# A change to a kernel

A Trainium2 kernel in Tile. Each change is traced through the code before it is run; then its result is given, and at the end why.

## The inputs

From the reference program:

~~~python
D_MODEL = 1024
BATCH = 1
SEQ = 512
DEPTH = 1
CHUNK = 64
N_META = 16
Q_BLOCK = 128
D_MIX = D_MODEL
FOX_HEADS = 8
FOX_HEAD_DIM = 64
FOX_WIDTH = FOX_HEADS * FOX_HEAD_DIM
HG_HEADS = 4
HG_EXPAND = 128
HG_HEAD_V = (D_MIX - FOX_WIDTH) // HG_HEADS
HG_K = HG_HEADS * HG_EXPAND
HG_V = HG_HEADS * HG_HEAD_V
D_FF = -(-8 * D_MODEL // (3 * 256)) * 256
EPS = 1e-6
MASK_VALUE = -1e30
LOG_F_MIN = -30.0
IN_SIZES = (FOX_WIDTH, FOX_WIDTH, FOX_WIDTH, FOX_HEADS, HG_K, HG_K, HG_V, HG_V)
IN_COLS = sum(IN_SIZES)
DEPTH_2 = 2
GRID_W = 64
CTX_LEN = 256
N_MIXERS = 2
HEAD_DIM = 64
DA_HEADS = D_MODEL // (2 * HEAD_DIM)
NA_HEADS = D_MODEL // HEAD_DIM
NA_WIN_ROWS = 8
NA_WIN_COLS = 16
D_FF_2 = ((8 * D_MODEL + 3 * 256 - 1) // (3 * 256)) * 256
ROPE_THETA = 10000.0
_drawn_inputs = setup_inputs
def setup_inputs(seed=0):
    out = dict(first_inputs(seed))
    for name, value in second_inputs(seed + 1).items():
        if name != "x":
            out[name + "_2"] = value
    return out
def setup_inputs(seed=0):
    import zlib
    import numpy as np
    out = dict(_drawn_inputs(seed))
    spreads = {}
    factors = {'norm_mix_w': 3.626,
     'hgrn_norm_w': 6.253,
     'norm_ffn_w': 4.3,
     'norm_final_w': 2.773,
     'norm_mix_2': 6.58,
     'norm_ffn_2': 3.185,
     'da_lambda_q1_2': 4.394,
     'da_lambda_k1_2': 8.0,
     'da_subln_2': 5.378,
     'na_rpb_2': 56.538,
     'norm_final_2': 8.144}
    for name, (base, spread) in spreads.items():
        noise = np.random.default_rng([zlib.crc32(name.encode()), seed]).standard_normal(out[name].shape)
        drawn = base * np.exp(spread * noise) if base else spread * noise
        out[name] = __import__('jax').numpy.asarray(drawn.astype(out[name].dtype))
    for name, factor in factors.items():
        out[name] = (out[name] * factor).astype(out[name].dtype)
    return out
~~~

## The kernel

This version passes the check below. Parts that the changes do not touch are left out, as marked.

~~~python
from contextlib import ExitStack
import numpy as np
import concourse.bass as bass
import concourse.tile as tile
from concourse import mybir
F32 = mybir.dt.float32
F32R = mybir.dt.float32r
BF16 = mybir.dt.bfloat16
U8 = mybir.dt.uint8
I32 = mybir.dt.int32
AF = mybir.ActivationFunctionType
ALU = mybir.AluOpType
AX = mybir.AxisListType
PSUM = bass.MemoryType.PSUM
DRAM = bass.MemoryType.DRAM
D = 1024
KT = D // 128
T = 512
NT = T // 128
CTX = 256
NM = 16
TM = NM + T
# ... lines 23 to 31 left out
NAK = CTX + 5 * 128
ADA_DELAY = 3000
def f32(ap):
    return ap.bitcast(F32)
class Pool:
    def __init__(self, es, tc, name, bufs, space=None, **tags):
        kw = {} if space is None else {"space": space}
        self.others = {}
        self.p, self.bufs, self.tags = es.enter_context(tc.tile_pool(name=name, bufs=bufs, **kw)), bufs, tags
    def tile(self, shape, dt, tag=None, name=None):
        tag = tag or name
        if tag in self.others:
            return self.others[tag].tile(shape, dt, tag, name)
        return self.p.tile(shape, dt, tag=tag, name=name, bufs=self.tags.get(tag, self.bufs))
class Kern:
    def __init__(self, ctx, tc, a, o):
        self.ctx, self.tc, self.nc, self.a, self.o = ctx, tc, tc.nc, a, o
        self.dmaq = 0
        self.const = Pool(ctx, tc, "const", 1)
        self.dram = Pool(ctx, tc, "dram", 1, DRAM)
# ... lines 52 to 54 left out
        self.ps = Pool(ctx, tc, "ps", 1, PSUM, acc=2)
        self.pss = None
        ctx.callback(lambda: self.pss.close())
        self.tmp = Pool(ctx, tc, "tmp", 4)
# ... lines 59 to 64 left out
        self.ps.others = {t: p for t in tags}
# ... lines 66 to 69 left out
    def mm(self, out, lhsT, rhs, start, stop):
        self.nc.tensor.matmul(out, lhsT, rhs, start=start, stop=stop)
# ... lines 72 to 86 left out
    def split(self, hi, lo, src, scale=None):
        self.nc.scalar.copy(hi, src)
        self.nc.vector.tensor_tensor(out=lo, in0=src, in1=f32(hi), op=ALU.subtract)
# ... lines 90 to 99 left out
    def rstd_rows(self, psp, acc, n, count, ptag="t"):
        nc = self.nc
        nt = -(-n // 128)
        ps = psp.tile([128, 512], F32, tag=ptag, name="ps_ss")
# ... lines 104 to 157 left out
        for c0, c1 in spans:
# ... lines 159 to 175 left out
    def block1_mix(self):
# ... lines 177 to 179 left out
        psp = self.ps
        xh, xl = [self.xtile(f"xh{k}") for k in range(KT)], [self.xtile(f"xl{k}") for k in range(KT)]
        es = ExitStack()
# ... lines 183 to 192 left out
        full, lat = ((0, 264), (264, 528)), ((NM, TM),)
        proj = lambda i, spans: self.proj_c(psp, a["w_in_c"][i], xh, xl, spans)
        tiles = [(NM + 128 * i, 128) for i in range(NT)] + [(0, NM)]
# ... lines 196 to 198 left out
        self.of = [mp.tile([128, T], F32, name=f"of{k}") for k in range(KT)]
        vst = mp.tile([128, NT + 1, FOX_H, 2, 64], F32R, name="vst")
        ffl = mp.tile([128, NT + 1, 8], F32, name="ffl")
        es = ExitStack()
        bp = Pool(es, tc, "h1", 1)
        ring = Pool(es, tc, "h1r", 2)
# ... lines 205 to 222 left out
        for h in range(HG_H):
            lf = bp.tile([128, TM], F32, name=f"hlf{h}")
            k0 = bp.tile([128, TM], F32, name=f"hk{h}")
            for ps, c0, c1 in proj(h, full):
                nc.scalar.activation(out=lf[:, c0:c1], in_=ps, func=AF.Sigmoid)
                nc.scalar.activation(out=k0[:, c0:c1], in_=ps, func=AF.Sigmoid, scale=-1.0)
# ... lines 229 to 231 left out
            hk.append(k0)
            hlf.append(lf)
        def silu(i, scale):
            q = bp.tile([128, T], F32, name=f"hqg{i}")
            for ps, c0, c1 in proj(i, lat):
# ... lines 237 to 241 left out
        for h in range(HG_H):
# ... lines 243 to 245 left out
            b = bp.tile([128, TM], F32, name=f"hb{h}")
            nc.vector.tensor_tensor_scan(out=b, data0=scanm, data1=lf, initial=0.0, op0=ALU.mult, op1=ALU.add)
            hb.append(b)
        hv = bp.tile([128, NT + 1, 512], F32, name="hv")
        for c in range(2):
            for ti, tn, ps in self.proj_t(psp, a["w_in_t"][c], 256, xh, xl, tiles):
                nc.scalar.copy(hv[:tn, ti, 256 * c:256 * c + 256], ps[:tn, :256])
        env = dict(bp=bp, ring=ring, psp=psp, lmask=lmask)
# ... lines 254 to 257 left out
        for c in (1, 0):
            w = 256 + 8 * c
            for ti, tn, ps in self.proj_t(psp, a["w_in_f"] if c else a["w_in_t"][2], w, xh, xl, tiles):
                v = ps[:tn, 0:256].rearrange("p (g e d) -> p g e d", g=2, e=2)
                for e in range(2):
                    dst = vst[:tn, ti, 4 * c + e:4 * c + 4:2]
                    self.split(dst[:, :, e], dst[:, :, 1 - e], v[:, :, e])
                if c:
                    nc.vector.tensor_tensor(out=ffl[:tn, ti], in0=ps[:tn, 256:264], in1=bias_f[:tn], op=ALU.add)
        es.close()
        es = ExitStack()
        bp = Pool(es, tc, "f1", 1)
        ring = Pool(es, tc, "f1r", 2, None, qs=4, ks=4)
# ... lines 271 to 273 left out
        nc.scalar.activation(out=fe, in_=fe, func=AF.Ln, bias=1.0)
        nc.vector.scalar_tensor_tensor(out=ffl, in0=ffl, scalar=0.0, in1=fe, op0=ALU.min, op1=ALU.subtract)
        lfT = bp.tile([8, TM], F32, name="lfT")
        ps = psp.tile([128, 512], F32, tag="acc", name="ps_lf")
        for i in range(NT):
            nc.tensor.transpose(ps[:8, 128 * i:128 * i + 128], ffl[:, i], self.ident)
        nc.scalar.copy(lfT[:, NM:], ps[:8])
        ps = psp.tile([128, 512], F32, tag="acc", name="ps_lfm")
        nc.tensor.transpose(ps[:8, :NM], ffl[:NM, NT], self.ident[:NM, :NM])
        nc.scalar.copy(lfT[:, :NM], ps[:8, :NM])
        one8 = bp.tile([8, TM], F32, name="one8")
        nc.gpsimd.memset(one8, 1.0)
        cT = bp.tile([8, TM], F32, name="cT")
        nc.vector.tensor_tensor_scan(out=cT, data0=one8, data1=lfT, initial=0.0, op0=ALU.mult, op1=ALU.add)
        nc.vector.tensor_scalar(out=cT, in0=cT, scalar1=-8.0, scalar2=None, op0=ALU.mult)
        cD = self.dram.tile([8, TM], F32, name="cD")
# ... lines 290 to 293 left out
        env = dict(ring=ring, psp=psp, proj=proj, vst=vst, cD=cD, causalb=causalb, full=full, lat=lat)
        job = self.fox_proj(0, env)
        for p in range(4):
            self.fox_pair(job, env)
            if p < 3:
                job = self.fox_proj(p + 1, env)
                if p == 2:
                    for k in (4, 5, 6, 7, 0, 1, 2):
                        self.out_split(k)
        self.out_split(3)
        es.close()
        mes.close()
    def fox_proj(self, p, env):
        nc, ring = self.nc, env["ring"]
        qt = ring.tile([128, 2, T], F32R, tag="qt", name="qt")
        kt = ring.tile([128, 2, TM], F32R, tag="kt", name="kt")
        for ps, c0, c1 in env["proj"](12 + 2 * p, env["full"]):
# ... lines 311 to 333 stand in the diff
            pt = []
            for i in range(NT):
                nk = NM + 128 * (i + 1)
                off = NM * i + 64 * i * (i + 1)
                pi = pts[:, off:off + nk]
                pt.append(pi)
                cuts = (0, nk) if nk <= 512 else (0, 264, nk)
                mx = self.small.tile([128, 2], F32, tag="fmx", name="fmx")
# ... lines 342 to 350 stand in the diff
                                                   scalar=-3.0e38, op0=ALU.add, op1=ALU.max, accum_out=mx[:, j:j + 1])
                st = self.small.tile([128, 3], F32, tag="fst", name="fst")
                if len(cuts) == 3:
                    nc.vector.tensor_tensor(out=mx[:, 0:1], in0=mx[:, 0:1], in1=mx[:, 1:2], op=ALU.max)
                nc.vector.tensor_scalar(out=st[:, 0:1], in0=mx[:, 0:1], scalar1=-0.125, scalar2=None, op0=ALU.mult)
                nc.scalar.activation(out=pi, in_=pi, func=AF.Exp, scale=0.125, bias=st[:, 0:1], accum_out=st[:, 1:2])
                nc.vector.reciprocal(out=st[:, 2:3], in_=st[:, 1:2])
                nc.vector.tensor_scalar(out=pi, in0=pi, scalar1=st[:, 2:3], scalar2=None, op0=ALU.mult)
            po = psp.tile([128, 512], F32, tag="o", name="ps_o")
            for j in [NT] + list(range(NT)):
                r, c0, i0 = (NM, 0, 0) if j == NT else (128, NM + 128 * j, j)
                tp = psp.tile([128, 512], F32, tag="t", name="ps_t")
                for i in range(i0, NT):
                    nc.tensor.transpose(tp[:r, 128 * i:128 * i + 128], pt[i][:, c0:c0 + r], self.ident)
                ph = ring.tile([128, T], F32R, tag="ph", name="ph")
                pl = ring.tile([128, T], F32R, tag="pl", name="pl")
                s = slice(128 * i0, T)
                self.split(ph[:r, s], pl[:r, s], tp[:r, s])
                v = env["vst"][:r, j, h].rearrange("p u d -> p (u d)")
                self.mm(po[:, s], v, ph[:r, s], j == NT, False)
                self.mm(po[:, s], v, pl[:r, s], False, j == NT - 1)
            m, x = slice(64 * e, 64 * e + 64), slice(64 - 64 * e, 128 - 64 * e)
            nc.scalar.copy(oT[m], po[x])
            nc.vector.tensor_tensor(out=oT[m], in0=oT[m], in1=po[m], op=ALU.add)
    def out_split(self, k):
        self.mh[k], self.ml[k] = self.xtile(f"mh{k}", T), self.xtile(f"ml{k}", T)
        self.split(self.mh[k], self.ml[k], self.of[k])
    def hgrn_head(self, h, env, q, k, b, lf, hv, gate):
        nc = self.nc
        ring, psp, bp = env["ring"], env["psp"], env["bp"]
        vs = slice(128 * h, 128 * h + 128)
        blk = lambda t: t[:, NM:].rearrange("p (n t) -> p n t", t=128)
        bB, qB, kB = blk(b), q.rearrange("p (n t) -> p n t", t=128), blk(k)
        at = ring.tile([128, NT, 128], F32, tag="at", name="at")
        nc.gpsimd.memset(at, 0.0)
        off = 0
        for m in LEVELS:
# ... lines 388 to 401 left out
            for n in range(NT):
                self.mm(ps[:, 64 * n:64 * n + 64], kf[:, 128 * n:128 * n + 128], qf[:, 64 * n:64 * n + 64], True, True)
# ... lines 404 to 419 left out
        ps = psp.tile([128, 512], F32, tag="s", name="ps_a2")
        for n in range(NT):
            fl = lambda t: t[:, n].rearrange("p s u -> p (s u)")
            self.mm(ps[:, 128 * n:128 * n + 128], fl(ke), fl(qe), True, True)
        nc.vector.copy_predicated(out=at, mask=env["lmask"][:, off:off + 128][:, None, :].broadcast_to([128, NT, 128]),
                                  data=ps.rearrange("p (n t) -> p n t", t=128))
        kd = ring.tile([128, TM], F32, tag="kd", name="kd")
# ... lines 427 to 441 left out
        nc.scalar.copy(ktk[:, :384], tp[:, :384])
        nc.scalar.copy(ktk[:NM, 384:], tp[:NM, 384:])
        su = psp.tile([128, 512], F32, tag="t", name="ps_su")
        self.mm(su[:, 384:512], ktk[:NM, 384:512], hv[:NM, NT, vs], True, True)
        for n in range(NT - 1):
            self.mm(su[:, 128 * n:128 * n + 128], ktk[:, 128 * n:128 * n + 128], hv[:, n, vs], True, True)
        st = ring.tile([128, NT, 128], F32, tag="st", name="st")
# ... lines 449 to 457 left out
        oh = self.of[4 + h]
# ... lines 459 to 482 left out
        for part, kt in enumerate(FPARTS):
# ... lines 484 to 518 left out
    def block1_ffn(self):
        nc, a, tc = self.nc, self.a, self.tc
        es = ExitStack()
        psp = self.ps
# ... lines 523 to 534 left out
    def block_seam(self, psp, s):
# ... lines 536 to 539 left out
        for k in range(KT):
# ... lines 541 to 544 left out
            else:
                new = self.tmp.tile([128, T], F32, tag="t", name="sqa2")
                nc.vector.tensor_tensor(out=new, in0=acc2, in1=sq, op=ALU.add)
                acc2 = new
        ps = psp.tile([128, 512], F32, tag="t", name="ps_ss")
        for i in range(NT):
            self.mm(ps[:, i:i + 1], acc[:, 128 * i:128 * i + 128], self.ones[:, 0:1], True, True)
            self.mm(ps[:, 4 + i:5 + i], acc2[:, 128 * i:128 * i + 128], self.ones[:, 0:1], True, True)
# ... lines 553 to 561 left out
        for q in (1, 0):
            for i in range(NT):
                self.mm(pb[q][:, 128 * i:128 * i + 128], r[:, q, i:i + 1].broadcast_to([128, 128]), self.ident, True, True)
# ... lines 565 to 570 left out
        for k in range(KT):
            t = self.tmp.tile([128, T], F32, tag="t", name="nt")
            nc.vector.tensor_tensor(out=perm(t), in0=nat(s["h"][k]), in1=nat(pb[1]), op=ALU.mult)
            xh, xl = self.xtile(f"lh{k}", T), self.xtile(f"ll{k}", T)
            nc.scalar.activation(out=xh, in_=t, func=AF.Identity, scale=wl[:, k:k + 1], bias=sh[:, k:k + 1])
            nc.vector.tensor_scalar(out=t, in0=t, scalar1=wl[:, k:k + 1], scalar2=sh[:, k:k + 1], op0=ALU.mult, op1=ALU.add)
            nc.vector.tensor_tensor(out=xl, in0=t, in1=f32(xh), op=ALU.subtract)
            self.x0h.append(xh)
            self.x0l.append(xl)
        self.h2d = self.dram.tile([KT, 128, T], F32, name="h2d")
        for k in range(KT):
            t = self.tmp.tile([128, T], F32, tag="t", name="h2")
# ... lines 583 to 595 left out
    def ada_job(self, es):
        nc, a = self.nc, self.a
        pool = Pool(es, self.tc, "ada", 1, None, adaw=3)
        conds = []
        for i in range(2):
# ... lines 601 to 603 left out
            conds.append(t)
# ... lines 605 to 619 left out
    def layer0(self):
        nc, a, tc = self.nc, self.a, self.tc
        lat = dict(n=T, tags=("acc", "s"), xh=self.x0h, xl=self.x0l, gate=self.mod(0, 0, 2))
        ctx = dict(n=CTX, tags=("acc", "s"), gate=self.mod(0, 1, 2))
        self.cxp = Pool(self.ctx, tc, "cxn", 16)
        es = ExitStack()
        psp = self.ps
        bp = Pool(es, tc, "l0", 1)
        ces = ExitStack()
        cx = Pool(ces, tc, "l0c", 1)
        ctx["h"] = [cx.tile([128, CTX], F32, name=f"c{k}") for k in range(KT)]
        for k in range(KT):
            nc.sync.dma_start(ctx["h"][k], a["ctxT"][:, k])
        self.norm_x(psp, ctx, self.amod(0, 1, 1, 24), self.mod(0, 1, 0))
        ces.close()
# ... lines 635 to 638 left out
        nc.vector.tensor_reduce(out=ls[:, 0:2], in_=lj, axis=AX.X, op=ALU.add)
        nc.scalar.activation(out=ls[:, 0:2], in_=ls[:, 0:2], func=AF.Exp)
        nlam = bp.tile([128, 1], F32, name="nlam")
        nc.vector.tensor_tensor(out=nlam, in0=ls[:, 1:2], in1=ls[:, 0:1], op=ALU.subtract)
        nc.vector.tensor_scalar(out=nlam, in0=nlam, scalar1=-LAM_INIT, scalar2=None, op0=ALU.add)
# ... lines 644 to 650 stand in the diff
        od = self.dram.tile([6, 128, CTX + T], F32, name="od")
        def out_split(h, o):
            for st, c0 in ((ctx, 0), (lat, CTX)):
                n = st["n"]
                st["oh"][h], st["ol"][h] = self.xtile(f"oh{h}", n), self.xtile(f"ol{h}", n)
                if o is None:
                    t = self.tmp.tile([128, n], F32, tag="t", name="od")
                    nc.sync.dma_start(t, od[h, :, c0:c0 + n])
                else:
                    t = o[:, c0:c0 + n]
                self.split(st["oh"][h], st["ol"][h], t)
        hd = self.da_proj(0, env)
        for h in range(8):
            o, st = self.da_head(hd, env)
            if h < 7:
                hd = self.da_proj(h + 1, env)
            if h == 7:
                for k in range(6):
                    out_split(k, None)
                out_split(6, o6)
            self.da_norm(o, st, env)
            if h < 6:
                nc.sync.dma_start(od[h], o)
            elif h == 6:
                o6 = o
            else:
                out_split(7, o)
        es.close()
        self.scores_psum(s=3, t=2)
        es = ExitStack()
        psp = self.ps
        hl = Pool(es, tc, "hl", 1)
        hp = Pool(es, tc, "l0f", 10, None, g512=2, g256=2)
        lat["h"] = [hl.tile([128, T], F32, name=f"hl{k}") for k in range(KT)]
        hcp = Pool(es, tc, "hcp", 1)
        ctx["h"] = [hcp.tile([128, CTX], F32, name=f"hc{k}") for k in range(KT)]
        for k in range(KT):
            nc.sync.dma_start(lat["h"][k], self.h2d[k])
            nc.sync.dma_start(ctx["h"][k], a["ctxT"][:, k])
        self.proj_res(psp, a["da_wo"], [lat, ctx])
        self.norm_x(psp, lat, self.amod(0, 0, 4, 53), self.mod(0, 0, 3))
        self.norm_x(psp, ctx, self.amod(0, 1, 4, 53), self.mod(0, 1, 3))
        lat["gate"], ctx["gate"] = self.mod(0, 0, 5), self.mod(0, 1, 5)
        self.ffn(psp, hp, a["w_gu2"][0], [a[f"w_dn2_{p}"][0] for p in range(3)], [lat, ctx])
        lat["gate"] = self.mod(1, 0, 2)
        self.norm_x(psp, lat, self.amod(1, 0, 1, 32), self.mod(1, 0, 0))
        self.norm_x(psp, ctx, self.amod(1, 1, 1, 32), self.mod(1, 1, 0))
        self.h3d = self.dram.tile([KT, 128, T], F32, name="h3d")
        for k in range(KT):
            nc.sync.dma_start(self.h3d[k], lat["h"][k])
        self.lat, self.cx = lat, ctx
        es.close()
    def da_proj(self, h, env):
# ... lines 704 to 737 stand in the diff
                hi, lo = self.split_w(a["da_v"][h // 2, s], KT // 2, 256)
                wh += hi
                wl += lo
            self.da_vs = vs = [ring.tile([128, 6, 2, 128], F32R, tag="v", name="v") for _ in range(2)]
            for ti in range(0, 6, 2):
                ps = psp.tile([128, 2, 256], F32, tag="acc", name="ps_v")
                for tj in range(2):
                    sr, t0 = (ctx, 128 * tj) if ti < 2 else (lat, 128 * (ti + tj) - CTX)
                    for k in range(KT):
                        xh, xl = (sr[x][k][:, t0:t0 + 128] for x in ("xh", "xl"))
                        self.mm(ps[:, tj], xh, wh[k], k == 0, False)
                        self.mm(ps[:, tj], xh, wl[k], False, False)
# ... lines 750 to 760 stand in the diff
            nkt = 2 if q0 == 0 else 6
            nk = 128 * nkt
            pth = ring.tile([128, 6, 256], F32R, tag="pth", name="pth")
            ptl = ring.tile([128, 6, 256], F32R, tag="ptl", name="ptl")
            for i0, ni in ((0, 2),) if q0 == 0 else ((0, 1), (1, 1)):
                qt = q0 // 128 + i0
                sc = psp.tile([128, 3 * 512], F32, tag="s3", name="ps_sc")
                pm = ring.tile([128, 2 * (CTX + T)], F32, tag="pm", name="pm")
                maps = [(i, m) for i in range(ni) for m in range(2)]
                n = len(maps) * nk
# ... lines 771 to 780 stand in the diff
                for x, (i, m) in enumerate(maps):
                    c = slice(x * nk, (x + 1) * nk)
                    nc.scalar.activation(out=pm[:, c], in_=sc[:, c], func=AF.Exp, scale=0.125, bias=mx[:, x:x + 1],
                                         accum_out=sm[:, m, qt + i:qt + i + 1])
                w = self.small.tile([128, 2], F32, tag="dw", name="dw")[:, :ni]
                nc.vector.reciprocal(out=w, in_=sm[:, 1, qt:qt + ni])
                nc.vector.scalar_tensor_tensor(out=w, in0=w, scalar=env["nlam"], in1=sm[:, 0, qt:qt + ni], op0=ALU.mult, op1=ALU.mult)
                tp = psp.tile([128, 6, 128], F32, tag="t2", name="ps_t")
                for i in range(ni):
                    pc = pm[:, 2 * i * nk:(2 * i + 1) * nk]
                    nc.vector.scalar_tensor_tensor(out=pc, in0=pm[:, (2 * i + 1) * nk:(2 * i + 2) * nk], scalar=w[:, i:i + 1], in1=pc,
# ... lines 792 to 794 left out
                c = slice(128 * i0, 128 * (i0 + ni))
                self.split(pth[:, :nkt, c], ptl[:, :nkt, c], tp[:, :nkt * ni].rearrange("p (j i) t -> p j (i t)", i=ni))
            po = psp.tile([128, 512], F32, tag="o", name="ps_o")[:, :256]
            for j in range(nkt):
                self.mm(po, v[:, j, 0], pth[:, j], j == 0, False)
                self.mm(po, v[:, j, 1], pth[:, j], False, False)
                self.mm(po, v[:, j, 0], ptl[:, j], False, j == nkt - 1)
            nc.scalar.copy(o[:, q0:q0 + 256], po)
        return o, sm[:, 0]
    def da_norm(self, o, s, env):
        nc, psp = self.nc, env["psp"]
        sq = env["ring"].tile([128, CTX + T], F32, tag="osq", name="osq")
        nc.scalar.activation(out=sq, in_=o, func=AF.Square)
        ps = psp.tile([128, 512], F32, tag="o", name="ps_ss")
        for i in range(6):
            self.mm(ps[:, i:i + 1], sq[:, 128 * i:128 * i + 128], self.ones[:, 0:1], True, True)
# ... lines 811 to 814 left out
        self.rsqrt(r, ms)
        pb = psp.tile([128, 6, 128], F32, tag="t2", name="ps_rb")
        for i in range(6):
            self.mm(pb[:, i], r[:, i:i + 1].broadcast_to([128, 128]), self.ident, True, True)
        nc.vector.scalar_tensor_tensor(out=o, in0=o, scalar=env["subw"], in1=pb.rearrange("p i t -> p (i t)"), op0=ALU.mult, op1=ALU.mult)
# ... lines 820 to 833 stand in the diff
            for k in range(KT):
                t = ep.tile([128, 128], F32R, name=f"e{x}{k}")
# ... lines 836 to 853 stand in the diff
        hp = Pool(es, tc, "l1f", 14, None, g512=2)
        hl = Pool(es, tc, "hl1", 1)
        lat["h"] = [hl.tile([128, T], F32, name=f"hm{k}") for k in range(KT)]
        for k in range(KT):
            nc.sync.dma_start(lat["h"][k], self.h3d[k])
        self.proj_res(psp, a["na_wo"], [lat])
        self.norm_x(psp, lat, self.amod(1, 0, 4, 61), self.mod(1, 0, 3))
        lat["gate"] = self.mod(1, 0, 5)
        self.ffn(psp, hp, a["w_gu2"][1], [a[f"w_dn2_{p}"][1] for p in range(3)], [lat])
        rb = self.rstd_rows(psp, self.sumsq(lat["h"], T), T, D)
        for k in range(KT):
            t = self.tmp.tile([128, T], F32, tag="t", name="fin")
# ... lines 866 to 872 stand in the diff
        qt = ring.tile([128, 2, T], F32R, tag="qt", name="qt")
        wh, wl = self.split_w(a["na_qk"][p, 0], KT, 128)
        ps = psp.tile([128, 512], F32, tag="acc", name="ps_q")
        self.mm3(ps, wh, wl, lat["xh"], lat["xl"])
        nc.scalar.activation(out=qt[:, 0], in_=ps, func=AF.Copy, scale=0.125)
        nc.vector.scalar_tensor_tensor(out=qt[:, 1], in0=ps, scalar=0.125, in1=f32(qt[:, 0]), op0=ALU.mult, op1=ALU.subtract)
        kt = ring.tile([128, 2, NAK], F32R, tag="kt", name="kt")
        wh, wl = self.split_w(a["na_qk"][p, 1], KT, 128)
        ps = psp.tile([128, 512], F32, tag="acc", name="ps_k")
        self.mm3(ps, wh, wl, lat["xh"], lat["xl"])
        ends = ps.rearrange("p (h t) -> p h t", t=64)[:, 0:8:7]
        e2 = lambda u, c: kt[:, u, c:c + 128].rearrange("p (h t) -> p h t", t=64)
        self.split(kt[:, 0, 384:768], kt[:, 1, 384:768], ps[:, 64:448])
        for c in (256, 768):
            self.split(e2(0, c), e2(1, c), ends)
# ... lines 888 to 903 stand in the diff
                h, l = self.split_w(a["na_v"][p // 2, s], KT // 2, 256)
                wh += h
                wl += l
            vs = [ring.tile([128, 6, 2, 2, 64], F32R, tag="v", name="v") for _ in range(2)]
            self.na_vs = vs
            for ti in range(6):
                st = ctx if ti < 2 else lat
                if ti % 2 == 0:
                    ps = psp.tile([128, 2, 256], F32, tag="acc", name="ps_v")
                for k in range(KT):
                    xs = []
                    for x in (st["xh"][k], st["xl"][k]):
                        if ti < 2:
                            xs.append(x[:, 128 * ti:128 * ti + 128])
                        elif ti < 5:
                            xs.append(x[:, 64 + 128 * (ti - 2):192 + 128 * (ti - 2)])
                        else:
                            xs.append(env["ends"][len(xs)][k])
                    self.mm(ps[:, ti % 2], xs[0], wh[k], k == 0, False)
                    self.mm(ps[:, ti % 2], xs[0], wl[k], False, False)
                    self.mm(ps[:, ti % 2], xs[1], wh[k], False, k == KT - 1)
                if ti % 2:
                    v5 = ps.rearrange("p t (g e d) -> p t g e d", g=2, e=2)
# ... lines 927 to 938 stand in the diff
            nc.gpsimd.memset(bias[:, 0], 0.0)
            nc.sync.dma_start(bias[:, 1:5], a["na_bias"][h])
            pth = ring.tile([128, NT, 4, 128], F32R, tag="pth", name="pth")
            ptl = ring.tile([128, NT, 4, 128], F32R, tag="ptl", name="ptl")
# ... lines 943 to 954 stand in the diff
                                               op0=ALU.add, op1=ALU.max, accum_out=st[:, 0:1])
                nc.vector.tensor_scalar(out=st[:, 0:1], in0=st[:, 0:1], scalar1=-1.0, scalar2=None, op0=ALU.mult)
                nc.scalar.activation(out=pt, in_=pt, func=AF.Exp, bias=st[:, 0:1], accum_out=st[:, 1:2])
                nc.vector.reciprocal(out=st[:, 2:3], in_=st[:, 1:2])
                nc.vector.tensor_scalar(out=pt, in0=pt, scalar1=st[:, 2:3], scalar2=None, op0=ALU.mult)
                tp = psp.tile([128, 4, 128], F32, tag="t", name="ps_t")
                for j in range(4):
                    nc.tensor.transpose(tp[:, j], pt[:, 128 * j:128 * j + 128], self.ident)
                self.split(pth[:, i], ptl[:, i], tp)
            po = psp.tile([128, NT, 128], F32, tag="o", name="ps_o")
            for j, ((i0, s0), (i1, s1)) in enumerate((((0, 0), (3, 0)), ((0, 1), (3, 1)), ((0, 3), (1, 2)), ((1, 3), (2, 2)), ((2, 3), (3, 2)), ((0, 2), (3, 3)))):
# ... lines 966 to 971 left out
                    pick = lambda t: t.rearrange("p n j t -> p (n j) t")[:, f0:f1 + 1:f1 - f0]
                self.mm(out, vv, pick(pth), j == 0, False)
                self.mm(out, vv, pick(ptl), False, j == 5)
            mn, x = slice(64 * e, 64 * e + 64), slice(64 - 64 * e, 128 - 64 * e)
# ... lines 976 to 981 stand in the diff
def colv(v):
    return np.ascontiguousarray(np.asarray(v).reshape(-1, 128).T)
def tmaj(x):
    return np.ascontiguousarray(x.T.reshape(KT, 128, -1).transpose(1, 0, 2))
def layout(x, meta, norm_mix_w, w_in, fox_f_bias, hgrn_lb_raw, hgrn_norm_w, w_out, norm_ffn_w,
# ... lines 987 to 990 left out
    A = {}
    A["xT"] = tmaj(x[0])
    A["metaT"] = tmaj(meta)
    A["ident"] = np.eye(128, dtype=np.float32)
    A["cols"] = np.concatenate(
        [colv(norm_mix_w[0]), colv(norm_ffn_w[0]), colv(norm_final_w), colv(norm_mix_2[0]), colv(norm_mix_2[1]),
         colv(hgrn_lb_raw[0]), np.repeat(fox_f_bias, 128, 0), colv(hgrn_norm_w[0]),
         colv(norm_ffn_2[0]), colv(norm_ffn_2[1]), colv(norm_final_2), colv(da_subln_2[0])], 1)
    w = w_in[0]
    fq, fk, fv, ff, hq, hf, hi, hg = np.split(w, np.cumsum([512, 512, 512, 8, 512, 512, 512]), axis=1)
# ... lines 1001 to 1003 left out
    A["w_in_c"] = cmaj(np.concatenate(cols, 1))
    wt = cmaj(np.concatenate([hi, fv[:, :256]], 1), 256)
    A["w_in_t"] = np.ascontiguousarray(wt.reshape(3, 128, 2, 4, 256).transpose(0, 2, 1, 3, 4))
    wf = cmaj(np.concatenate([fv[:, 256:], ff], 1), 264)
    A["w_in_f"] = np.ascontiguousarray(wf.reshape(128, 2, 4, 264).transpose(1, 0, 2, 3))
    m = np.ones((128, TM), np.float32)
    m[:, [0] + [NM + 128 * i for i in range(NT)]] = 0
    A["scanm"] = m
    i = np.arange(128)
    A["causal"] = np.where(i[None, :] <= i[:, None], 0, -1e30).astype(np.float32)
    ms = []
    for lv in LEVELS:
        t = i.reshape(-1, 2, lv)[:, 1].reshape(-1)
        s = i[:, None]
        ms.append((s // (2 * lv) == t[None] // (2 * lv)) & (s % (2 * lv) < lv))
    ms.append((i[:, None] // 2 == i[None] // 2) & (i[:, None] <= i[None]))
    A["lmask"] = np.concatenate(ms, 1).astype(np.float32)
    A["w_out_c"] = cmaj(w_out[0])
    def gu(g, u):
        return np.ascontiguousarray(np.stack([cmaj(g), cmaj(u)], 1))
    def dn(w):
        out, f0 = [], 0
        for kt in FPARTS:
            out.append(cmaj(w[128 * f0:128 * (f0 + kt)]))
            f0 += kt
        return out
    A["w_gu1"] = gu(w_ffn_gate[0], w_ffn_up[0])
    for p, x_ in enumerate(dn(w_ffn_down[0])):
        A[f"w_dn1_{p}"] = x_
    A["w_gu2"] = np.stack([gu(ffn_w_gate_up_2[l][:, :FF], ffn_w_gate_up_2[l][:, FF:]) for l in range(2)])
    for p, x_ in enumerate(zip(*[dn(ffn_w_down_2[l]) for l in range(2)])):
        A[f"w_dn2_{p}"] = np.stack(x_)
    A["ada_w"] = np.ascontiguousarray(ada_w_2.transpose(0, 2, 1).reshape(2, 48, 128, D))
    A["ada_b"] = np.concatenate([colv(ada_b_2[0]), colv(ada_b_2[1])], 1)
    A["conds"] = np.stack([np.repeat(c_2, 128, 0), np.repeat(c_ctx_2[None], 128, 0)])
    A["ctxT"] = tmaj(ctx_2[0])
    A["lam"] = np.repeat(np.stack([da_lambda_q1_2[0], da_lambda_q2_2[0], da_lambda_k1_2[0], da_lambda_k2_2[0]])[None], 128, 0)
    d1 = np.concatenate([np.arange(16), 32 + np.arange(16)])
    wq = da_wqkv_2[0]
# ... lines 1043 to 1049 stand in the diff
    A["da_wo"] = cmaj(da_wo_2[0])
    t = np.arange(T)
# ... lines 1052 to 1058 stand in the diff
    A["na_wo"] = cmaj(na_wo_2[0])
    half = lambda h: 64 * h + np.arange(64)
    T3, Ts = np.concatenate([half(0), half(7)]), [np.arange(64, 192), np.arange(192, 320), np.arange(320, 448)]
    keys = [T3] + Ts + [T3]
    flat = np.concatenate([na_rpb_2[0].reshape(16, -1), np.full((16, 1), -1e30, np.float32)], 1)
    ix = np.full((4, 128, 256), 15 * 31)
    for q in range(4):
        tq, tk = 128 * q + np.arange(128), np.concatenate([keys[q], keys[q + 1]])
        rq, cq, rk, ck = tq % 8, tq // 8, tk % 8, tk // 8
        st = np.clip(cq - 8, 0, 48)[:, None]
        ok = (ck[None] >= st) & (ck[None] < st + 16)
        i_ = (rk[None] - rq[:, None] + 7) * 31 + np.clip(ck[None] - cq[:, None] + 15, 0, 30)
        ix[q] = np.where(ok, i_, 15 * 31)
    A["na_bias"] = np.ascontiguousarray(flat[:, ix.transpose(1, 0, 2)])
    return A
def kernel(**inputs):
# ... lines 1075 to 1078 left out
    a = {n: nc.dram_tensor(n, v.shape, mybir.dt.from_np(v.dtype), kind="ExternalInput").ap() for n, v in arrays.items()}
    out = nc.dram_tensor("out", (KT, 128, T), F32, kind="ExternalOutput").ap()
    with tile.TileContext(nc) as tc:
        with ExitStack() as ctx:
            k = Kern(ctx, tc, a, out)
# ... lines 1084 to 1090 left out
    return np.ascontiguousarray(y.transpose(2, 1, 0).reshape(1, T, D))
~~~

## The check

Each version is built for the chip and then run in the instruction-level simulator with its race detector on. The run must end, and the outputs must be finite and agree with the reference within bounds. A version can fail by a data race, a semaphore race, a deadlock, NaN or inf, wrong values, a read of memory that it has not written, or a refusal by the build. The simulator fills memory that was never written with NaN and refuses most reads of bytes that still belong to an earlier tile. Tile gives a tile its slot at its first write; tiles of one tag take their slots in the order in which the code first writes them, while other ready work may be reordered; a deadlock over slots is found when the kernel is built.

## Change 1, to the kernel above

~~~diff
--- before.py
+++ after.py
@@ -311,23 +311,34 @@
             self.split(kt[:, 0, c0:c1], kt[:, 1, c0:c1], ps)
         for ps, c0, c1 in env["proj"](13 + 2 * p, env["lat"]):
             self.split(qt[:, 0], qt[:, 1], ps)
+        qs, ks = self.stack_qk(ring, qt, kt)
         job = []
         for e in range(2):
             h = 2 * p + e
-            qs = ring.tile([128, T], F32R, tag="qs", name="qs")
-            ks = ring.tile([128, 2, TM], F32R, tag="ks", name="ks")
-            for u in range(2):
-                s = slice(64 * u, 64 * u + 64)
-                nc.sync.dma_start(f32(qs[s]), f32(qt[64 * e:64 * e + 64, u]))
-                nc.sync.dma_start(f32(ks[s]), f32(kt[64 * e:64 * e + 64]))
             cb = ring.tile([128, TM], F32, tag="cb", name="cb")
             nc.sync.dma_start(cb, env["cD"][h:h + 1].broadcast_to([128, TM]))
-            job.append((h, qs, ks, cb))
+            job.append((h, qs[e], ks[e], (qt, kt), cb))
         return job
+    def stack_qk(self, ring, qt, kt):
+        qs, ks = [], []
+        for e in range(2):
+            q = ring.tile([128, qt.shape[2]], F32R, tag="qs", name="qs")
+            k = ring.tile([128, kt.shape[2]], F32R, tag="ks", name="ks")
+            own, other = slice(64 * e, 64 * e + 64), slice(64 - 64 * e, 128 - 64 * e)
+            for u, s in enumerate((own, other)):
+                self.nc.sync.dma_start(f32(q[s]), f32(qt[own, u]))
+                self.nc.sync.dma_start(f32(k[s]), f32(kt[own, 0]))
+            qs.append(q)
+            ks.append(k)
+        return qs, ks
+    def mm_scores(self, out, e, qs, ks, qk, q, k, last=True):
+        own = slice(64 * e, 64 * e + 64)
+        self.mm(out, qs[:, q], ks[:, k], True, False)
+        self.mm(out, qk[0][own, 0, q], qk[1][own, 1, k], False, last)
     def fox_pair(self, job, env):
         nc = self.nc
         ring, psp = env["ring"], env["psp"]
-        for h, qs, ks, cb in job:
+        for h, qs, ks, qk, cb in job:
             p, e = divmod(h, 2)
             oT = self.of[p]
             pts = ring.tile([128, NT * NM + 128 * 10], F32, tag="foxp", name="foxp")
@@ -342,9 +353,7 @@
                 for j, (c0, c1) in enumerate(zip(cuts, cuts[1:])):
                     ps = psp.tile([128, 512], F32, tag="s", name="ps_s")
                     w = c1 - c0
-                    q = qs[:, 128 * i:128 * i + 128]
-                    self.mm(ps[:, :w], q, ks[:, 0, c0:c1], True, False)
-                    self.mm(ps[:, :w], q, ks[:, 1, c0:c1], False, c1 != nk)
+                    self.mm_scores(ps[:, :w], e, qs, ks, qk, slice(128 * i, 128 * i + 128), slice(c0, c1), c1 != nk)
                     if c1 == nk:
                         self.mm(ps[:, w - 128:w], self.identb, env["causalb"], False, True)
                     nc.vector.tensor_tensor_reduce(out=pi[:, c0:c1], in0=ps[:, :w], in1=cb[:, c0:c1], scale=1.0,
@@ -644,7 +653,7 @@
         subw = bp.tile([128, 1], F32, name="subw")
         nc.vector.tensor_scalar(out=subw, in0=self.cols[:, 77:78], scalar1=1.0 - LAM_INIT, scalar2=None, op0=ALU.mult)
         rope = self.load(bp, "rope", a["rope"])
-        ring = Pool(es, tc, "l0r", 1, None, qs=4, ks=4, v=3, pm=2, of=3, qk=2, rw=2)
+        ring = Pool(es, tc, "l0r", 1, None, qs=4, ks=4, kt=2, v=3, pm=2, of=3, rw=2)
         self.scores_psum(s3=1, t2=1)
         env = dict(psp=psp, ring=ring, rope=rope, nlam=nlam, subw=subw, lat=lat, ctx=ctx)
         lat["oh"], lat["ol"], ctx["oh"], ctx["ol"] = ([None] * KT for _ in range(4))
@@ -704,34 +713,25 @@
         nc, a = self.nc, self.a
         psp, ring, lat, ctx = env["psp"], env["ring"], env["lat"], env["ctx"]
         cos, sin = env["rope"][:, 0], env["rope"][:, 1]
-        st = [[], []]
+        qk = []
         for u in range(2):
             wh, wl = self.split_w(a["da_qk"][h, u], KT, 128)
-            pt = ring.tile([128, 2, CTX + T], F32R, tag="qk", name="qk")
+            pt = ring.tile([128, 2, CTX + T], F32R, tag="kt" if u else "qt", name="qk")
             pc = psp.tile([128, 512], F32, tag="acc", name="ps_qc")[:, :CTX]
             self.mm3(pc, wh, wl, ctx["xh"], ctx["xl"])
             self.split(pt[:, 0, :CTX], pt[:, 1, :CTX], pc)
             pl = psp.tile([128, 512], F32, tag="acc", name="ps_ql")
             self.mm3(pl, wh, wl, lat["xh"], lat["xl"])
             xs = ring.tile([128, T], F32, tag="rw", name="rw")
-            for d in (0, 64):
-                nc.scalar.copy(xs[d:d + 64], pl[64 - d:128 - d])
+            for d in range(0, 128, 32):
+                nc.scalar.copy(xs[d:d + 32], pl[d ^ 32:(d ^ 32) + 32])
             ta = self.tmp.tile([128, T], F32, tag="t", name="ta")
             nc.vector.tensor_tensor(out=ta, in0=pl, in1=cos, op=ALU.mult)
             nc.vector.tensor_tensor(out=xs, in0=xs, in1=sin, op=ALU.mult)
             nc.vector.tensor_tensor(out=ta, in0=ta, in1=xs, op=ALU.add)
             self.split(pt[:, 0, CTX:], pt[:, 1, CTX:], ta)
-            for m in range(2):
-                if u:
-                    t = ring.tile([128, 2, CTX + T], F32R, tag="ks", name="ks")
-                else:
-                    t = ring.tile([128, CTX + T], F32R, tag="qs", name="qs")
-                for p in range(2):
-                    s = slice(64 * p + 32 * m, 64 * p + 32 * m + 32)
-                    for w in range(2):
-                        d = 32 * p + 64 * w
-                        nc.sync.dma_start(f32(t[d:d + 32]), f32(pt[s] if u else pt[s, w]))
-                st[u].append(t)
+            qk.append(pt)
+        qs, ks = self.stack_qk(ring, *qk)
         if h % 2 == 0:
             wh, wl = [], []
             for s in range(2):
@@ -750,11 +750,11 @@
                         self.mm(ps[:, tj], xl, wh[k], False, k == KT - 1)
                 for e in range(2):
                     self.split(vs[e][:, ti:ti + 2, 0], vs[e][:, ti:ti + 2, 1], ps[:, :, 128 * e:128 * e + 128])
-        return st[0], st[1], self.da_vs[h % 2]
+        return qs, ks, qk, self.da_vs[h % 2]
     def da_head(self, hd, env):
         nc = self.nc
         psp, ring = env["psp"], env["ring"]
-        qs, ks, v = hd
+        qs, ks, qk, v = hd
         o = ring.tile([128, CTX + T], F32, tag="of", name="of")
         sm = self.small.tile([128, 2, 6], F32, tag="dsum", name="dsum")
         for q0 in range(0, CTX + T, 256):
@@ -771,10 +771,8 @@
                 for x, (i, m) in enumerate(maps):
                     c0, c1 = x * nk, (x + 1) * nk
                     cuts = [c0] + [c for c in (512, 1024) if c0 < c < c1] + [c1]
-                    q = qs[m][:, 128 * (qt + i):128 * (qt + i) + 128]
                     for b0, b1 in zip(cuts, cuts[1:]):
-                        for u in range(2):
-                            self.mm(sc[:, b0:b1], q, ks[m][:, u, b0 - c0:b1 - c0], u == 0, u == 1)
+                        self.mm_scores(sc[:, b0:b1], m, qs[m], ks[m], qk, slice(128 * (qt + i), 128 * (qt + i) + 128), slice(b0 - c0, b1 - c0))
                 mx = self.small.tile([128, 4], F32, tag="dmx", name="dmx")[:, :len(maps)]
                 nc.vector.tensor_reduce(out=mx, in_=sc[:, :n].rearrange("p (x k) -> p x k", k=nk), axis=AX.X, op=ALU.max)
                 nc.vector.tensor_scalar(out=mx, in0=mx, scalar1=-0.125, scalar2=None, op0=ALU.mult)
@@ -820,14 +818,12 @@
     def layer1(self):
         nc, a, tc = self.nc, self.a, self.tc
         lat, ctx = self.lat, self.cx
-        oes = ExitStack()
-        op = Pool(oes, tc, "l1o", 1)
-        of = [op.tile([128, T], F32, name=f"ofn{k}") for k in range(KT)]
         es = ExitStack()
         psp = self.ps
-        ring = Pool(es, tc, "l1r", 1, None, qs=4, ks=3, v=3, bias=2, pt=3)
+        od = self.dram.tile([6, 128, T], F32, name="od1")
+        ring = Pool(es, tc, "l1r", 1, None, qs=4, ks=4, qt=2, kt=2, v=3, bias=2, pt=3, of=3)
         lat["oh"], lat["ol"] = [None] * KT, [None] * KT
-        env = dict(psp=psp, ring=ring, lat=lat, ctx=ctx, of=of)
+        env = dict(psp=psp, ring=ring, lat=lat, ctx=ctx)
         ep = Pool(es, tc, "l1e", 1)
         ends = [[], []]
         for u, x in enumerate(("xh", "xl")):
@@ -836,18 +832,24 @@
                 nc.gpsimd.tensor_copy(out=t.rearrange("p (h t) -> p h t", t=64), in_=f32(lat[x][k]).rearrange("p (h t) -> p h t", t=64)[:, 0:8:7])
                 ends[u].append(t)
         env["ends"] = ends
-        def out_split(p):
+        def out_split(p, o):
+            if o is None:
+                o = self.tmp.tile([128, T], F32, tag="t", name="od")
+                nc.sync.dma_start(o, od[p])
             lat["oh"][p], lat["ol"][p] = self.xtile(f"oh{p}", T), self.xtile(f"ol{p}", T)
-            self.split(lat["oh"][p], lat["ol"][p], of[p])
+            self.split(lat["oh"][p], lat["ol"][p], o)
         job = self.na_proj(0, env)
         for p in range(8):
-            self.na_pair(job, env)
+            o = self.na_pair(job, env)
             if p < 7:
                 job = self.na_proj(p + 1, env)
-            if p == 6:
-                for k in range(7):
-                    out_split(k)
-        out_split(7)
+            if p < 6:
+                nc.sync.dma_start(od[p], o)
+            else:
+                if p == 6:
+                    for k in range(6):
+                        out_split(k, None)
+                out_split(p, o)
         es.close()
         es = ExitStack()
         psp = self.ps
@@ -866,7 +868,6 @@
             nc.vector.scalar_tensor_tensor(out=t, in0=lat["h"][k], scalar=self.cols[:, 69 + k:70 + k], in1=rb, op0=ALU.mult, op1=ALU.mult)
             nc.sync.dma_start(self.o[k], t)
         es.close()
-        oes.close()
     def na_proj(self, p, env):
         nc, a = self.nc, self.a
         psp, ring, lat, ctx = env["psp"], env["ring"], env["lat"], env["ctx"]
@@ -888,16 +889,7 @@
         pc = psp.tile([128, 512], F32, tag="acc", name="ps_kc")[:, :CTX]
         self.mm3(pc, wh, wl, ctx["xh"], ctx["xl"])
         self.split(kt[:, 0, :CTX], kt[:, 1, :CTX], pc)
-        qs, ks = [], []
-        for e in range(2):
-            q = ring.tile([128, T], F32R, tag="qs", name="qs")
-            k = ring.tile([128, 2, NAK], F32R, tag="ks", name="ks")
-            for u in range(2):
-                s = slice(64 * u, 64 * u + 64)
-                nc.sync.dma_start(f32(q[s]), f32(qt[64 * e:64 * e + 64, u]))
-                nc.sync.dma_start(f32(k[s]), f32(kt[64 * e:64 * e + 64]))
-            qs.append(q)
-            ks.append(k)
+        qs, ks = self.stack_qk(ring, qt, kt)
         if p % 2 == 0:
             wh, wl = [], []
             for s in range(2):
@@ -927,12 +919,12 @@
                     for g in range(2):
                         for e in range(2):
                             self.split(vs[g][:, ti - 1:ti + 1, e, e], vs[g][:, ti - 1:ti + 1, e, 1 - e], v5[:, :, g, e])
-        return p, qs, ks, self.na_vs[p % 2]
+        return p, qs, ks, (qt, kt), self.na_vs[p % 2]
     def na_pair(self, job, env):
         nc, a = self.nc, self.a
         psp, ring, lat = env["psp"], env["ring"], env["lat"]
-        p, qs, ks, v = job
-        oT = env["of"][p]
+        p, qs, ks, qk, v = job
+        oT = ring.tile([128, T], F32, tag="of", name="of")
         for e in range(2):
             h = 2 * p + e
             bias = ring.tile([128, 5, 256], F32, tag="bias", name="bias")
@@ -943,12 +935,10 @@
             for i in range(NT):
                 ps = psp.tile([128, 512], F32, tag="s", name="ps_s")
                 pt = ring.tile([128, 512], F32, tag="pt", name="pt")
-                q = qs[e][:, 128 * i:128 * i + 128]
                 c0 = 256 + 128 * i
                 cuts = ((0, 0, 512),) if i == 0 else ((0, 0, 256), (256, c0, 256))
                 for d, c, w in cuts:
-                    for u in range(2):
-                        self.mm(ps[:, d:d + w], q, ks[e][:, u, c:c + w], u == 0, u == 1)
+                    self.mm_scores(ps[:, d:d + w], e, qs[e], ks[e], qk, slice(128 * i, 128 * i + 128), slice(c, c + w))
                 st = self.small.tile([128, 3], F32, tag="nst", name="nst")
                 h2 = lambda t: t.rearrange("p (a b) -> p a b", b=256)
                 nc.vector.tensor_tensor_reduce(out=h2(pt), in0=h2(ps), in1=bias[:, 0:i + 2:i + 1], scale=1.0, scalar=-3.0e38,
@@ -976,6 +966,7 @@
             pf = po.rearrange("p n t -> p (n t)")
             nc.scalar.copy(oT[mn], pf[x])
             nc.vector.tensor_tensor(out=oT[mn], in0=oT[mn], in1=pf[mn], op=ALU.add)
+        return oT
 def cmaj(w, n=128):
     k, c = w.shape
     return np.ascontiguousarray(w.reshape(k // 128, 128, c // n, n).transpose(2, 1, 0, 3))
@@ -1043,7 +1034,7 @@
     qk = []
     for h in range(8):
         for u in range(2):
-            qk.append(wq[:, np.concatenate([1024 * u + 128 * h + 64 * m + d1 + 16 * p for p in range(2) for m in range(2)])])
+            qk.append(wq[:, np.concatenate([1024 * u + 128 * h + 64 * m + d1 + 16 * p for m in range(2) for p in range(2)])])
     A["da_qk"] = cmaj(np.concatenate(qk, 1)).reshape(8, 2, 128, KT, 128)
     halves = lambda w: np.ascontiguousarray(cmaj(w, 256).reshape(-1, 128, 2, 4, 256).transpose(0, 2, 1, 3, 4))
     A["da_v"] = halves(wq[:, 2048:])
@@ -1052,7 +1043,7 @@
     fr = (1.0 / (np.float32(10000.0) ** (np.arange(0, 32, 2, dtype=np.float32) / np.float32(32)))).astype(np.float32)
     row, colm = (t % 8).astype(np.float32), (t // 8).astype(np.float32)
     ang = np.concatenate([row[None] * fr[:, None], colm[None] * fr[:, None]], 0)
-    A["rope"] = np.ascontiguousarray(np.stack([np.tile(np.cos(ang), (4, 1)), np.repeat([-1, 1], 64)[:, None] * np.tile(np.sin(ang), (4, 1))], 1).astype(np.float32))
+    A["rope"] = np.ascontiguousarray(np.stack([np.tile(np.cos(ang), (4, 1)), np.tile(np.repeat([-1, 1], 32), 2)[:, None] * np.tile(np.sin(ang), (4, 1))], 1).astype(np.float32))
     wq = na_wqkv_2[0]
     A["na_qk"] = np.ascontiguousarray(np.stack([cmaj(wq[:, :1024]), cmaj(wq[:, 1024:2048])], 1))
     A["na_v"] = halves(wq[:, 2048:])
~~~

### Trace

1. The diff, hunk by hunk.
- `fox_proj`: the stacking moves into `stack_qk`. `ks` becomes [128, TM] and holds only `kt[own, 0]` twice. The job now carries `(qt, kt)`.
- `mm_scores`: two matmuls into one PSUM range, K=128 with start, then K=64 from `qt` and `kt` at partition 0 or 64.
- `fox_pair`: calls `mm_scores` on tag "s".
- `l0r`: tag `qk`=2 is replaced by `kt`=2 and `qt` at the default of 1.
- `da_proj`: the rope swap is in blocks of 32, followed by `stack_qk`.
- `da_head`: calls `mm_scores` on `sc` (tag "s3").
- `layer1`: the `of` pool is removed and replaced by DRAM `od1`, ring tag `of`=3, `qt`=2, `kt`=2, `ks`=4.
- `na_proj`, `na_pair`: `stack_qk`, `mm_scores`, and `oT` from the ring.
- `layout`: new column order for `da_qk` and a new rope sign pattern.

2. Arithmetic of `mm_scores`. For e=0, own=0:64 and other=64:128.
- `q[own]` gets `qt[own, 0]` (hi) and `q[other]` gets `qt[own, 1]` (lo). Both halves of `k` get `kt[own, 0]`.
- The first matmul gives q_hi·k_hi + q_lo·k_hi. The second gives q_hi·k_lo.
- Only q_lo·k_lo is dropped, a product of two rounding residues.
- For e=1 the halves are mirrored and the sum is the same. All 128 partitions of `q` and `k` are written before they are read.

3. Do the two matmuls collide in a bank?
- The first, `qs[:, q]` by `ks[:, k]`, spans PE rows 0 to 127.
- The second, `qk[0][own, 0, q]` by `qk[1][own, 1, k]`, has K=64. Its row tile starts at 0 for e=0 and at 64 for e=1. Both operands start on the same partition, so the tile position is legal.
- The Trainium skill, "PSUM — Partial Sum Buffer", states that two TensorE writes from different row tiles of one tiling mode into one bank and quadrant collide.
- Tile gives two TensorE instructions queue order only, so each neighbour of a K=64 matmul has to be checked.

4. Neighbours in `fox_pair`, i=0: nk=144, cuts (0,144).
- The order is K=128, K=64, then the `identb` matmul on columns 16:144. Whether `identb` spans 128 rows is set in lines left out, but its output is 128 partitions by 128 columns against a 128×128 causal mask.
- At i=3, nk=528 and the cuts are 264 and 264, each in a fresh `ps`.
- All K=64 writes into one `ps` use the same `e`. Each is next to a full-height matmul that shares its rows, so the two are not disjoint row tiles of one mode.
- Flags: start is on the first matmul. Stop is on the second unless c1 == nk, where the mask matmul stops the group. This is unchanged.

5. Neighbours in `da_head`, q0=0: nk=256, maps (0,0), (0,1), (1,0), (1,1).
- Columns 0:256 (m=0) and 256:512 (m=1) share bank 0. That bank therefore gets a K=64 write from row tile 0 and later one from row tile 64.
- The PE order is full(0:256), half0(0:256), full(256:512), half64(256:512).
- The Trainium skill, "TensorE: Matmul & The Clock Gate", states that matmuls start and end in program order and run concurrently when they sit in distinct row groups.
- The full-height matmul between half0 and half64 occupies the rows of both, so the two halves are never adjacent.
- For q0=256, nk=768: map 0 cuts are 0, 512, 768, and map 1 cuts are 768, 1024, 1536. Bank 1 gets half0 on 512:768, then full on 768:1024, then half64. The separator is again present.
- How the race detector treats a full tile next to a half tile in one bank is not stated. This is the open risk.
- Written bits: each group finishes before the next start clears the bank's bits, and clearing leaves the data in place.

6. Slots in `l0r`, with `qt`=1.
- The code order is `da_proj(0)`, `da_head(0)`, `da_proj(1)`, `da_norm`, `da_head(1)`.
- `qt` of head h is now last read by the matmuls of `da_head(h)`. These precede the `mm3` calls of `da_proj(h+1)` in the code.
- The first write of the new `qt` is `self.split(pt[:, 0, :CTX], ...)`. It waits for those reads while holding one "acc" slot.
- `da_head` takes "s3", "t2" and "o" and needs no "acc", so it can finish and release `qt`. No cycle forms.
- `kt`=2 and `qs`, `ks`=4 cover two heads.
- Bytes per partition: `qt` + `kt` grow from 2×6144 to 3×6144. `ks` falls from 4×6144 to 4×3072. The net is 6144 less.

7. Slots in `f1r`. `qt` and `kt` have 2 slots each. `fox_pair(p)` reads them before `fox_proj(p+1)` is written, so two slots are enough. `ks` shrinks from 4×4224 to 4×2112.

8. Rope layout.
- The new column order per head is m outer, p inner. Partitions 0:32 are m0 p0, 32:64 are m0 p1, 64:96 are m1 p0, and 96:128 are m1 p1. So own=64m:64m+64 is map m, as `mm_scores(…, m, …)` needs.
- The partner of p0 is p1, 32 partitions away. `d ^ 32` gives 0←32, 32←0, 64←96, 96←64, and all four blocks of `xs` are written.
- Each copy is a 32-partition ScalarE read of PSUM starting on a quadrant boundary, with a single input.
- The sign `np.tile(np.repeat([-1, 1], 32), 2)` is − on p0 and + on p1, the same relation as the old order, where p0 filled 0:64.
- `ang` has 32 rows tiled four times, which matches each block.

9. `layer1` outputs.
- `oT` is taken once per pair. e=0 writes `oT[0:64]` and e=1 writes `oT[64:128]`, each by a copy before the add.
- For p=0 to 5, `od[p]` is stored. At p=6, after `na_proj(7)`, `od[0..5]` are reloaded and split, then `out_split(6, o)` runs. At p=7, `out_split(7, o)` runs.
- `od` is a DRAM pool tile, so Tile orders each reload after its store.
- The `xtile` allocations are seven pairs after `na_proj(7)` and one pair at the end, the same count at the same points as before. The body of `xtile` is left out.
- The reload takes a "t" slot of `tmp` and frees it after the split. `na_pair` shows no use of `tmp`.

10. Space in `l1r` (NAK=896).
- `ks` goes from 3×7168=21504 to 4×3584=14336.
- `qt` gains 4096, `kt` gains 7168, and `of` gains 6144.
- The `l1o` pool of 16384 bytes is removed.
- Net: −7168+4096+7168+6144−16384 = −6144. The later FFN stage also gains room.
- Key slices end at c0+256 = 640+256 = 896 = NAK, in range for both `ks` and `kt`.

11. Forecast. The values, first writes, slots and space all close. The riskiest new access is the K=64 matmul from row tile 64 into a bank of `sc` already written from row tile 0. It is closed by `self.mm(out, qs[:, q], ks[:, k], True, False)`, which always stands between the two. The remaining doubt is a bank conflict reported for the mixed tile heights, or a refusal of an F32R operand at partition 64. A pass is expected.

Verdict before the run: it passes the check (chance of passing: 66 in 100).

### Result

The version failed with a data race.

~~~text
PsumBankConflict: PSUM bank conflict (core 0): PE WRITE(ps_sc_7377) and the earlier PE WRITE(ps_sc_7377) both use PSUM bank 3, partitions 0-31, and nothing orders them: the earlier instruction is PE instruction #3757 and engine PE is only synchronized with PE instructions through #3659. PSUM collision: two Tensor Engine matmuls from different row tiles (stationary operands at SBUF partitions 0 and 64, tiling mode 64x128) write the same PSUM bank quadrant (partitions 0-127 and 0-127) without ordering. The PE array runs different row tiles of one tiling mode concurrently; on trn2 this is NRT error 1004 (PSUM_COLLISION) at 4 or more fp32 columns per matmul and silently wrong sums at 1-2 columns.
Prior Instruction I-7380 :  PE Matmult out=[dt.float32@ps_sc_7377_set:[[1536, 128], [1, 256]]] in=[dt.float32r@qk_7124_set+768:[[1536, 64], [1, 256]], dt.float32r@qk_7054_set:[[1536, 64], [1, 128]]] start_tensor_calc=False stop_tensor_calc=True tile_size=(64, 128) tile_position=(0, 0) 
Current Instruction I-7382 :  PE Matmult out=[dt.float32@ps_sc_7377_set+256:[[1536, 128], [1, 256]]] in=[dt.float32r@qk_7124_set+99072:[[1536, 64], [1, 256]], dt.float32r@qk_7054_set+98304:[[1536, 64], [1, 128]]] start_tensor_calc=False stop_tensor_calc=True tile_size=(64, 128) tile_position=(64, 0) 
~~~

## Trying a fix

Both instructions are the last `self.mm` of `mm_scores`, called in `da_head`. The prior one (map 0, row tile 0) writes columns 0:256 of `ps_sc`, the current one (map 1, row tile 64) columns 256:512. This is `q0 == 0`, `i == 0`: nk=256 puts both maps in the tile's first 512-column bank, here bank 3. The full-height matmul between them gives no wait, since PE is synchronized only through #3659 and the prior is #3757. The separator in steps 5 and 11 is thus no ordering. Change 1 set this off with the K=64 product at `own`. At nk=768 the maps also share the second bank. A repair must supply a cross-engine wait between maps. Reducing each map before the next one's matmuls does so with no further PSUM. `fox_pair` and `na_pair` keep one `e` per `ps`.

~~~diff
--- before.py
+++ after.py
@@ -769,4 +769,5 @@
                 maps = [(i, m) for i in range(ni) for m in range(2)]
                 n = len(maps) * nk
+                mx = self.small.tile([128, 4], F32, tag="dmx", name="dmx")[:, :len(maps)]
                 for x, (i, m) in enumerate(maps):
                     c0, c1 = x * nk, (x + 1) * nk
@@ -774,6 +775,5 @@
                     for b0, b1 in zip(cuts, cuts[1:]):
                         self.mm_scores(sc[:, b0:b1], m, qs[m], ks[m], qk, slice(128 * (qt + i), 128 * (qt + i) + 128), slice(b0 - c0, b1 - c0))
-                mx = self.small.tile([128, 4], F32, tag="dmx", name="dmx")[:, :len(maps)]
-                nc.vector.tensor_reduce(out=mx, in_=sc[:, :n].rearrange("p (x k) -> p x k", k=nk), axis=AX.X, op=ALU.max)
+                    nc.vector.tensor_reduce(out=mx[:, x:x + 1], in_=sc[:, c0:c1].rearrange("p (x k) -> p x k", k=nk), axis=AX.X, op=ALU.max)
                 nc.vector.tensor_scalar(out=mx, in0=mx, scalar1=-0.125, scalar2=None, op0=ALU.mult)
                 for x, (i, m) in enumerate(maps):
~~~

The reduce of map 0 waits for its K=64 matmul. Map 1's first matmul writes a bank that this reduce reads, and Tile serializes two engines within one bank of a tile, even at other columns. PE is then synchronized past the earlier row tile, for nk=256 and nk=768 alike. The maxima, slots and space are unchanged. The risks are that the dependency is kept by columns rather than by bank, or that a later fault was hidden; both look small. Chance of passing: 86 in 100.

The patched version passed the check.

The run confirms that a reduce between the maps orders the two row tiles in the simulator; the patched version was not run on a chip. The patch cures the fault and keeps the K=64 product. It gives up overlap: map 1's first matmul now waits for all of map 0's reduce. "A repair must supply a cross-engine wait between maps" is too narrow: a common start partition for both maps' K=64 operands would do as well.

## Why change 1 failed

The Trainium skill, "PSUM — Partial Sum Buffer", gives the rule: different row tiles must not write one bank and quadrant at the same time, and software has to order them. Before the change both score matmuls of `da_head` had K=128, so no two row tiles existed there.

On trn2 such a collision gives status 1004. Whether the full-height matmul between the pair prevents overlap on a chip is not shown here, since the run was in the simulator.

The trace in hindsight. Step 5 found the exact pair, a bank that "gets a K=64 write from row tile 0 and later one from row tile 64". It then dismissed it: "The full-height matmul between half0 and half64 occupies the rows of both, so the two halves are never adjacent." It assumed that not adjacent means ordered. Starting and ending in program order does not exclude overlap, and step 3 had already noted that Tile gives such a pair queue order only. In the failing version the maxima of all maps were taken by one `tensor_reduce` after the loop, so no other engine stood between the halves. Step 3 narrowed the search wrongly when it asked only for "each neighbour" of a K=64 matmul to be checked, and step 5 repeated its error for q0=256 with "The separator is again present."

Step 5 put "the open risk" in the wrong place, on a full tile next to a half tile, while the message names the two half tiles. Step 11 named the right access and wrongly declared it "closed by" the K=128 matmul. Step 4 holds: it noted that each `ps` serves one e, which is what protects `fox_pair`. Step 5's "bank 0" is relative to the tile. The doubt about F32R at partition 64 was unfounded: the build accepted it, and the patched version, which still uses it, passed. The byte counts hold.

To carry over. When a change adds matmuls with K below 128, list for each PSUM bank the start partitions of their operands. Two row tiles of one mode writing the same quadrant of one bank need a real wait or an explicit drain, separate PSUM tiles or a common start partition, and a full-height matmul between them does not count as ordering for the race detector.
